# A change to a kernel

A Trainium2 kernel in raw Bass. Each change is traced through the code before it is run; then its result is given, and at the end why.

## The inputs

From the reference program:

~~~python
D_MODEL = 1024
BATCH = 1
SEQ = 512
DEPTH = 2
GRID_W = 64
CTX_LEN = 256
N_MIXERS = 2
D_FF = 4 * D_MODEL
N_MOD = 6
NORM_EPS = 1e-6
MLA_HEADS = 8
MLA_NOPE = 128
MLA_ROPE = 64
MLA_V = 128
MLA_Q_RANK = 384
MLA_KV_RANK = 256
ROPE_BASE = 10000.0
Q_BLOCK = 128
GLA_HEADS = 4
GLA_DK = D_MODEL // 2 // GLA_HEADS
GLA_DV = D_MODEL // GLA_HEADS
GLA_GATE_RANK = 16
GLA_TAU = 16.0
GLA_CHUNK = 64
N_MIXERS_2 = 4
DN_ALPHA = (2.0 * DEPTH) ** 0.25
DN_BETA = (8.0 * DEPTH) ** -0.25
LN_EPS = 1e-5
GDN_HEADS = 8
GDN_DK = D_MODEL // GDN_HEADS
GDN_DV = D_MODEL // GDN_HEADS
GDN_CONV = 4
GDN_CHUNK = 64
RET_HEADS = 4
RET_DK = D_MODEL // RET_HEADS
RET_DV = 2 * D_MODEL // RET_HEADS
RET_CHUNK = 128
RET_ROPE_BASE = 10000.0
GMLP_CHUNK = 128
GMLP_WIDTH = 2 * D_MODEL
GMLP_GROUPS = 8
SB_HEADS = 16
SB_DH = D_MODEL // SB_HEADS
SB_BLOCK = 128
FFN_HIDDEN = ((8 * D_MODEL // 3 + 255) // 256) * 256
FFN_CONV = 3
F32 = jnp.float32
_drawn_inputs = setup_inputs
def setup_inputs(seed=0):
    out = dict(first_inputs(seed))
    for name, value in second_inputs(seed + 1).items():
        if name != "x":
            out[name + "_2"] = value
    return out
def setup_inputs(seed=0):
    import zlib
    import numpy as np
    out = dict(_drawn_inputs(seed))
    spreads = {}
    factors = {'mla_g_q': 8.0,
     'mla_g_kv': 5.35,
     'gla_b_gate': 3.069,
     'gla_g_o': 51.139,
     'cond_b_2': 34.928,
     'ada_b_2': 4.539,
     'ffn_conv_b_2': 8.0,
     'gdn_norm_w_2': 21.352}
    for name, (base, spread) in spreads.items():
        noise = np.random.default_rng([zlib.crc32(name.encode()), seed]).standard_normal(out[name].shape)
        drawn = base * np.exp(spread * noise) if base else spread * noise
        out[name] = jnp.asarray(drawn.astype(out[name].dtype))
    for name, factor in factors.items():
        out[name] = (out[name] * factor).astype(out[name].dtype)
    return out
~~~

## The kernel

This version passes the check below. Parts that the changes do not touch are left out, as marked.

~~~python
import numpy as np
import concourse.bass as bass
from concourse import mybir
from contextlib import ExitStack
ACT = mybir.ActivationFunctionType
ALU = mybir.AluOpType
F32 = mybir.dt.float32
U32 = mybir.dt.uint32
XY = mybir.AxisListType.XY
P = 128
D = 1024
DB = D // P
CTX, SEQ = 256, 512
T = CTX + SEQ
HALF = T // 2
FF = 4096
FFB = FF // P
HID = 2816
HIDB = HID // P
MLA_H, NOPE, ROPE, Q_RANK, KV_RANK = 8, 128, 64, 384, 256
GLA_H, GLA_DV, GATE_RANK = 4, 256, 16
GDN_H = 8
RET_H, RET_DV = 4, 512
ALPHA = (2.0 * 2) ** 0.25
QT, KT = T // P, T // P
LT = SEQ // P
LEVELS = [1, 2, 4, 8, 16, 32, 64]
VEC = {}
# ... lines 29 to 40 left out
VEC_TILES = _rows // P
STAGES = [
# ... lines 43 to 49 left out
    ("ret_head", 4, 4, 12), ("ret_out", 1, 4, 8),
    ("ffn1_up", 11, 2, 2), ("ffn1_down", 4, 2, 2),
]
GROUP0, UNIT0, GROUPS, UNITS = {}, {}, {}, {}
_g = _u = 0
for _s, _n, _gi, _ui in STAGES:
    GROUP0[_s], UNIT0[_s], GROUPS[_s], UNITS[_s] = _g, _u, _gi, _ui
    _g, _u = _g + _n * _gi, _u + _n * _ui
    assert _gi % 2 == 0 and _ui % 2 == 0
MOD_W = 256
MOD_Q = DB // 2
MOD_CHUNKS = 6 * D // MOD_W
MOD_IT, MOD_UNIT = MOD_CHUNKS // 4, MOD_CHUNKS // 8
MOD_AT = 512 - 96
NORMS = {}
_b = 0
for _k, (_s, _n) in enumerate([
    ("h0", 8), ("cq", 3), ("ckv", 2), ("y0", 8), ("h0m", 8), ("y0m", 8),
    ("h1", 8), ("y1", 8), ("h1m", 8), ("y1m", 8),
    ("ln0", 8), ("ln0f", 8), ("ln1", 8), ("ln1f", 8),
]):
    NORMS[_s] = (_k, _b, _n)
    _b += _n
class Steps:
    def __init__(self, eng, sem):
        self.eng, self.sem, self.n, self.it, self.per, self.local = eng, sem, 0, None, 0, 0
    def did(self, ins):
        ins.then_inc(self.sem, 1)
        if self.it is None:
            self.n += 1
        else:
            self.local += 1
    def settle(self):
        v = self.n if self.it is None else self.it * self.per + (self.n + self.local)
        self.eng.wait_ge(self.sem, v)
    def enter(self, it, per):
        self.it, self.per, self.local = it, per, 0
    def leave(self, iterations):
        assert self.local == self.per, (self.local, self.per)
        self.n, self.it = self.n + iterations * self.per, None
def first_and_second_block(nc, A, out):
    ctx = ExitStack()
    with ctx:
        def sb(name, shape, dt=F32):
            return ctx.enter_context(nc.sbuf_tensor(name, shape, dt))
        def sem(name):
            return ctx.enter_context(nc.semaphore(name))
# ... lines 97 to 100 left out
        base_tab = sb("base_tab", [P, 2 * P])
        ident, ones = base_tab[:, 0:P], base_tab[:, P:2 * P]
        tab = sb("tab", [P, 2048])
        cols = sb("cols", [P, VEC_TILES, P])
        cs = sb("cs", [P, DB, 3])
# ... lines 106 to 108 left out
        sq = sb("sq", [P, 2, T])
        rstd = sb("rstd", [P, T])
        gate1 = sb("gate1", [P, DB, 2, GATE_RANK])
        gate2 = sb("gate2", [GATE_RANK, 2, P])
# ... lines 113 to 116 left out
        acc = ctx.enter_context(nc.psum_tensor("acc", [P, 2, 2, 512], F32))
        sc = ctx.enter_context(nc.psum_tensor("sc", [P, 2, 2, 512], F32))
        at = [0]
        def carve(*shape):
            n = int(np.prod(shape))
            a = arena[:, at[0]:at[0] + n]
            at[0] += n
            assert at[0] <= FFB * T, at[0]
            if len(shape) == 1:
                return a
            names = " ".join(f"a{i}" for i in range(len(shape)))
            return a.rearrange(f"p ({names}) -> p {names}", **{f"a{i}": s for i, s in enumerate(shape)})
# ... lines 129 to 203 left out
        r_raw = carve(2, 2, SEQ)
        r_sqr = r_raw.rearrange("p a b n -> p (a b) n")
        r_tmp = carve(2, SEQ)
        r_rot = carve(2, 2, SEQ)
        r_v = carve(LT, RET_DV)
        r_gate = carve(4, SEQ)
        r_s = carve(LT, SEQ)
        r_o = carve(4, SEQ)
        r_out = carve(16, SEQ)
        mod_w = tab[:, 0:1024].rearrange("p (s k n) -> p s k n", s=2, k=2)
        mod_acc = tab[:, 1024:2048].rearrange("p (s v n) -> p s v n", s=2, v=2)
        mod_psum = sc[:, 1, 1, :]
        rot2, dup, rotdup = tab[:, 0:P], tab[0:64, P:2 * P], tab[0:64, 2 * P:3 * P]
        rcos, rsin = tab[:, 384:384 + SEQ], tab[:, 896:896 + SEQ]
        keep64, tri_fb = tab[:, 0:T], tab[:, T:T + 2 * P]
        lvl_mask = [tab[:, l * P:(l + 1) * P] for l in range(7)]
        causal, last_row, keep128 = tab[:, 896:1024], tab[:, 1024:1152], tab[:, 1152:1664]
        const_in = sem("const_in")
        x_in = sem("x_in")
        gate1_in, ab_in = sem("gate1_in"), sem("ab_in")
# ... lines 224 to 226 left out
        w_loaded = [sem(f"w_loaded{s}") for s in range(2)]
        w_used = sem("w_used")
        acc_ready = sem("acc_ready")
        acc_free = [sem(f"acc_free{s}") for s in range(2)]
        dve_step, act_step = sem("dve_step"), sem("act_step")
        vec_turned, cols_ready = sem("vec_turned"), sem("cols_ready")
        x_turned, x_moved = sem("x_turned"), sem("x_moved")
        c_ready, e_ready = sem("c_ready"), sem("e_ready")
        ada_done, mod_ready = sem("ada_done"), sem("mod_ready")
        mod_loaded = [sem(f"mod_loaded{s}") for s in range(2)]
        mod_used = [sem(f"mod_used{s}") for s in range(2)]
        mod_summed = sem("mod_summed")
        x_ready = sem("x_ready")
        n_sq, n_used = sem("n_sq"), sem("n_used")
        n_std = sem("n_std")
        n_mul, h_ready = sem("n_mul"), sem("h_ready")
        n_mean, n_cent = sem("n_mean"), sem("n_cent")
        lat_ready, krope_ready = sem("lat_ready"), sem("krope_ready")
        qrope_ready, s_ready = sem("qrope_ready"), sem("s_ready")
        p_max, p_exp, p_ready = sem("p_max"), sem("p_exp"), sem("p_ready")
# ... lines 247 to 258 left out
        def unit(stage, j):
            return acc[:, (UNIT0[stage] + j) % 2]
        def flat(a):
            return a.rearrange("p a n -> p (a n)")
        def halves(a):
            return a.rearrange("p (h n) -> p h n", h=2)
        def chunks(a):
            return a.rearrange("p e (c n) -> p (e c) n", n=P)
        def loaded(eng, stage, it, j):
            g = GROUP0[stage] + j
            eng.wait_ge(w_loaded[g % 2], 16 * (g // 2 + 1) + it * (8 * GROUPS[stage]))
            return g % 2
        def finished(eng, stage, it, j):
            eng.wait_ge(acc_ready, UNIT0[stage] + j + 1 + it * UNITS[stage])
        def emptied(eng, stage, it, j):
            u = UNIT0[stage] + j
            eng.wait_ge(acc_free[u % 2], u // 2 + 1 + it * (UNITS[stage] // 2))
        def claim(eng, stage, it, j):
            u = UNIT0[stage] + j
            if u >= 2:
                eng.wait_ge(acc_free[u % 2], u // 2 + it * (UNITS[stage] // 2))
        def free(ins, stage, j):
            ins.then_inc(acc_free[(UNIT0[stage] + j) % 2], 1)
        def col(name, i):
            t, r, _ = VEC[name]
            return cols[:, t, r + i:r + i + 1]
        def vec(name, i, n):
            t, r, _ = VEC[name]
            return cols[:, t, r + i:r + i + n]
        def dyncol(name, i):
            t, r, _ = VEC[name]
            return cols[:, t, bass.ds(i + r, 1)]
        def piece(phase, it, i, q, by=1):
            return by * ((MOD_CHUNKS * phase + i) * (MOD_Q // 2) + q // 2 + 1) + it * (by * MOD_IT * MOD_Q // 2)
        rows = lambda a: a.rearrange("(r p) -> r p", p=P)
        rows2 = lambda a: a.rearrange("l (r p) -> (l r) p", p=P)
        rows3 = lambda a: a.rearrange("l i (r p) -> (l i r) p", p=P)
        vec_sources = [
            ("ada_b", rows2(A["ada_b"])), ("c", rows2(A["c"])), ("c_ctx", rows(A["c_ctx"])), ("c_2", rows2(A["c_2"])),
            ("cond_b", rows(A["cond_b_2"])), ("ada_b_2", rows2(A["ada_b_2"])), ("ln_g_2", rows3(A["ln_g_2"])),
            ("norm_g", rows3(A["norm_g"])), ("ln_b_2", rows3(A["ln_b_2"])), ("mla_g_q", rows2(A["mla_g_q"])),
            ("mla_g_kv", rows2(A["mla_g_kv"])), ("gla_b_gate", rows3(A["gla_b_gate"])), ("gla_g_o", rows2(A["gla_g_o"])),
            ("gdn_norm_w", rows(A["gdn_norm_w_2"])), ("conv_w0", rows2(A["ffn_conv_w_2"][0])),
            ("conv_b", rows2(A["ffn_conv_b_2"])), ("conv_w1", rows2(A["ffn_conv_w_2"][1])),
            ("gdn_conv_w", rows2(A["gdn_conv_w_2"])),
        ]
        consts = 16 * (1 + len(vec_sources))
        vec_rows = [max(VEC[n][1] + VEC[n][2] for n, _ in vec_sources if VEC[n][0] == t) for t in range(VEC_TILES)]
        block = ctx.enter_context(nc.Block())
        @block.sync
        def _(sp):
            def slot_free(stage, it, j):
                g = GROUP0[stage] + j
                if g >= 2:
                    sp.wait_ge(w_used, g + it * GROUPS[stage])
                return g % 2
            def load(stage, it, j, src, k, n):
                s = slot_free(stage, it, j)
                dst = wring[s][:, 0:k * n].rearrange("p (k n) -> p k n", k=k)
                sp.dma_start(dst, src).then_inc(w_loaded[s], 16)
            def blocks(w):
                return w.rearrange("(k p) n -> p k n", p=P)
            aw = [blocks(A["ada_w" if l < 2 else "ada_w_2"][l % 2]) for l in range(4)]
            for j in range(4):
                load("ada", 0, j, aw[0][:, :, j * 512:(j + 1) * 512], DB, 512)
            def in_columns(stage, w, n, k):
                wv, its = blocks(w), w.shape[1] // n // 2
                if dict((s, i) for s, i, _, _ in STAGES)[stage] == 1:
                    for j in range(2 * its):
                        load(stage, 0, j, wv[:, :, j * n:(j + 1) * n], k, n)
                    return
                with sp.Fori(0, its) as it:
                    for j in range(2):
                        load(stage, it, j, wv[:, :, bass.ds(it * (2 * n) + j * n, n)], k, n)
            def down(stage, w, k, phase=None):
                wv = blocks(w)
                with sp.Fori(0, 4) as it:
                    for j in range(2):
                        load(stage, it, j, wv[:, :, bass.ds(it * (2 * P) + j * P, P)], k, P)
                        if phase is None:
                            continue
                        for i in range(j * MOD_UNIT, (j + 1) * MOD_UNIT):
                            for q in range(MOD_Q):
                                sp.wait_ge(mod_used[q % 2], piece(phase, it, i, q))
                                sp.dma_start(mod_w[:, q % 2], aw[phase + 1][:, 2 * q:2 * q + 2, bass.ds(
                                    it * (MOD_IT * MOD_W) + i * MOD_W, MOD_W)]).then_inc(mod_loaded[q % 2], 16)
            load("mla_in", 0, 0, blocks(A["mla_w_dq"][0]), DB, Q_RANK)
            load("mla_in", 0, 1, blocks(A["mla_w_dkv"][0]), DB, KV_RANK + ROPE)
            cw = blocks(A["cond_w_2"])
            uq, ukv = blocks(A["mla_w_uq"][0]), blocks(A["mla_w_ukv"][0])
            with sp.Fori(0, MLA_H // 2) as it:
                load("mla_pair", it, 0, uq[:, :, bass.ds(it * 384, 384)], 3, 384)
                load("mla_pair", it, 1, ukv[:, :, bass.ds(it * 512, 512)], 2, 512)
                for j in range(2):
                    load("mla_pair", it, 2 + j, aw[0][:, :, bass.ds(it * 1024 + 2 * D + j * 512, 512)], DB, 512)
                for j in range(2):
                    load("mla_pair", it, 4 + j, cw[:, :, bass.ds(it * 256 + j * P, P)], DB, P)
# ... lines 356 to 359 left out
            w2 = A["gla_w_gate2"][0].rearrange("d r n -> r d n")
            with sp.Fori(0, GLA_H) as it:
                sp.wait_ge(acc_ready, UNIT0["gla_head"] - UNITS["gla_head"] + 8 + it * UNITS["gla_head"])
                sp.dma_start(gate2[:, :, :], w2[:, :, bass.ds(it * P, P)]).then_inc(gate2_in, 16)
                load("gla_head", it, 0, gq[:, :, bass.ds(it * P, P)], DB, P)
                load("gla_head", it, 1, gk[:, :, bass.ds(it * P, P)], DB, P)
# ... lines 366 to 368 left out
            in_columns("mlp1_up", A["mlp_w1"][1], 512, DB)
            sp.wait_ge(g_done, GLA_H + 1)
            down("mlp1_down", A["mlp_w2"][1], FFB, 1)
            gi = blocks(A["gdn_w_in_2"])
            with sp.Fori(0, GDN_H // 2) as it:
                for j in range(4):
                    load("gdn_pair", it, j, gi[:, :, bass.ds(it * 256 + j * D, 256)], DB, 256)
            in_columns("gdn_out", A["gdn_w_out_2"], 512, DB)
            def ffn(i):
                up = blocks(A["ffn_up_2"][i])
                with sp.Fori(0, HIDB // 2) as it:
                    for j in range(2):
                        load(f"ffn{i}_up", it, j, up[:, :, bass.ds(it * 256 + j * HID, 256)], DB, 256)
                if i == 0:
                    sp.wait_ge(d_done, GDN_H // 2 + 1)
                down(f"ffn{i}_down", A["ffn_down_2"][i], HIDB, 2 if i == 0 else None)
            ffn(0)
            ri = blocks(A["ret_w_in_2"])
            with sp.Fori(0, RET_H) as it:
                load("ret_head", it, 0, ri[:, :, bass.ds(it * 256, 256)], DB, 256)
                load("ret_head", it, 1, ri[:, :, bass.ds(it * 256 + D, 256)], DB, 256)
# ... lines 390 to 395 left out
            for t in range(LT):
                sp.wait_ge(o_moved, t + 1)
                sp.dma_start(out[0, t * P:(t + 1) * P, :], o_tok[:, t, :]).then_inc(out_done, 16)
            sp.wait_ge(out_done, 16 * LT)
        @block.tensor
        def _(pe):
            def group(stage, it, j, k, n):
                s = loaded(pe, stage, it, j)
                begun[0] = True
                return wring[s][:, 0:k * n].rearrange("p (k n) -> p k n", k=k)
            begun = [False]
            def mm(o, lhsT, rhs, start, stop):
                ins = pe.matmul(o, lhsT, rhs, start=start, stop=stop)
                if begun[0]:
                    ins.then_inc(w_used, 1)
                    begun[0] = False
                return ins
            def linear(u, w, m, x, n, nk, rows=P, at=0):
                for k in range(nk):
                    if n == T:
                        for h in range(2):
                            last = mm(u[at:at + rows, h, 0:HALF], w[:, k, m:m + rows],
                                      x(k)[:, h * HALF:(h + 1) * HALF], k == 0, k == nk - 1)
                    else:
                        last = mm(u[at:at + rows, 0, 0:n], w[:, k, m:m + rows], x(k), k == 0, k == nk - 1)
                return last
            def square_sum(name, n):
                _, b0, nb = NORMS[name]
                for b in range(nb):
                    pe.wait_ge(n_sq, b0 + b + 1)
                    s = sq[:, (b0 + b) % 2]
                    if n == T:
                        for h in range(2):
                            last = pe.matmul(sc[:, 0, h, 0:HALF], ones, s[:, h * HALF:(h + 1) * HALF],
                                             start=b == 0, stop=b == nb - 1)
                    else:
                        last = pe.matmul(sc[:, 0, 0, 0:n], ones, s[:, 0:n], start=b == 0, stop=b == nb - 1)
                    last.then_inc(n_used, 1)
            def mean_sum(stage):
                for b in range(DB):
                    emptied(pe, stage, *divmod(b, UNITS[stage]))
                    last = pe.matmul(sc[:, 0, 1, :], ones, xT[:, b, CTX:T], start=b == 0, stop=b == DB - 1)
                last.then_inc(n_mean, 1)
            seq_h = lambda k: hT[:, k, CTX:T]
# ... lines 440 to 455 left out
            def modulation(w, m, o, x):
                for k in range(DB):
                    last = mm(o, w[:, k, m * P:(m + 1) * P], x(k), k == 0, k == DB - 1)
                return last
            for j in range(4):
                w = group("ada", 0, j, DB, 512)
                for m in range(4):
                    c = MOD_AT + (4 * j + m) * 2
                    last = modulation(w, m, mod_psum[:, c:c + 2], lambda k: cs[:, k, 0:2])
            last.then_inc(ada_done, 1)
            def mod_sum(phase, it, i, nv):
                pe.wait_ge(mod_used[1], piece(phase, it, i, MOD_Q - 1) + 1)
                for b in range(MOD_W // P):
                    for v in range(nv):
                        c = MOD_AT + (i * (MOD_W // P) + b) * nv + v
                        for s in (v,) if nv == 2 else (0, 1):
                            last = pe.matmul(mod_psum[:, bass.ds(it * (MOD_IT * MOD_W // P * nv) + c, 1)],
                                             mod_acc[:, i % 2, s, b * P:(b + 1) * P], ones[:, 0:1],
                                             start=nv == 2 or s == 0, stop=nv == 2 or s == 1)
                last.then_inc(mod_summed, 1)
            def down(stage, n, h, nk, phase=None, nv=1):
                with pe.Fori(0, 4) as it:
                    for j in range(2):
                        w = group(stage, it, j, nk, P)
                        claim(pe, stage, it, j)
                        for k in range(nk):
                            if n == T:
                                for s in range(2):
                                    last = mm(unit(stage, j)[:, s, 0:HALF], w[:, k, :], h(k)[:, s * HALF:(s + 1) * HALF],
                                              k == 0, k == nk - 1)
                            else:
                                last = mm(unit(stage, j)[:, 0, 0:n], w[:, k, :], h(k), k == 0, k == nk - 1)
                            if phase is not None and (k + 1) % (nk // MOD_UNIT) == 0 and k + 1 < nk:
                                i = (k + 1) // (nk // MOD_UNIT) - 1
                                mod_sum(phase, it, j * MOD_UNIT + i, nv)
                        last.then_inc(acc_ready, 1)
            pe.wait_ge(h_ready, 8)
            w = group("mla_in", 0, 0, DB, Q_RANK)
            for j in range(6):
                if j == 3:
                    w = group("mla_in", 0, 1, DB, KV_RANK + ROPE)
                claim(pe, "mla_in", 0, j)
                linear(unit("mla_in", j), w, (j % 3) * P, all_h, T, DB,
                       rows=P if j < 5 else ROPE).then_inc(acc_ready, 1)
# ... lines 500 to 513 left out
            S = "mla_pair"
            columns = [None]
            with pe.Fori(0, MLA_H // 2) as it:
# ... lines 517 to 542 left out
                def scores(n):
                    e, t = n // QT, n % QT
                    spans = [(0, 0, CTX)] if t < 2 else [(h, h * HALF, HALF) for h in range(2)]
                    for h, k0, w in spans:
                        pe.matmul(sc[:, n % 2, h, 0:w], qn[:, e, t * P:(t + 1) * P], kn[:, e, k0:k0 + w],
                                  start=True, stop=False)
                        last = pe.matmul(sc[:, n % 2, h, 0:w], qr[:, t * P:(t + 1) * P], krope[:, e, k0:k0 + w],
                                         start=False, stop=True)
                    last.then_inc(s_ready, 1)
# ... lines 552 to 574 left out
                for n in range(2 * QT):
                    if n + 1 < 2 * QT:
                        scores(n + 1)
                    weigh(n)
            def out_proj(stage, x, n, nk, per):
                for j in range(8):
                    if j % per == 0:
                        w = group(stage, 0, j // per, nk, per * P)
                    claim(pe, stage, 0, j)
                    linear(unit(stage, j), w, (j % per) * P, x, n, nk).then_inc(acc_ready, 1)
            emptied(pe, "mla_pair", 3, 33)
            out_proj("mla_out", lambda k: attn[:, k, :], T, DB, 4)
            def mlp(i, n, x, h):
                up = f"mlp{i}_up"
                with pe.Fori(0, 4) as it:
                    for j in range(8):
                        if j % 4 == 0:
                            w = group(up, it, j // 4, DB, 512)
                        claim(pe, up, it, j)
                        linear(unit(up, j), w, (j % 4) * P, x, n, DB).then_inc(acc_ready, 1)
                pe.wait_ge(relu_free, 32 * (i + 1) + 2)
                if i == 0:
                    pe.wait_ge(mod_ready, 2)
                    pe.wait_ge(e_ready, 1)
                down(f"mlp{i}_down", n, h, FFB, i, 2 - i)
# ... lines 600 to 612 left out
            S = "gla_head"
# ... lines 614 to 709 left out
            S = "gdn_pair"
# ... lines 711 to 736 left out
                def products(j, left, right, wait=None):
                    claim(pe, S, it, j)
                    for e, c in tiles:
                        t = slice(c * P, (c + 1) * P)
                        last = pe.matmul(unit(S, j)[:, e, t], left[:, e, t], right[:, e, t], start=True, stop=True)
                    last.then_inc(acc_ready, 1)
# ... lines 743 to 799 left out
            def ffn(i):
                up = f"ffn{i}_up"
                with pe.Fori(0, HIDB // 2) as it:
                    for j in range(2):
                        w = group(up, it, j, DB, 256)
                        claim(pe, up, it, j)
                        for b in range(2):
                            for k in range(DB):
                                last = mm(unit(up, j)[:, b, :], w[:, k, b * P:(b + 1) * P], seq_h(k), k == 0, k == DB - 1)
                        last.then_inc(acc_ready, 1)
                emptied(pe, up, HIDB // 2 - 1, 1)
                down(f"ffn{i}_down", SEQ, lambda k: hid2[:, k, :], HIDB, 2 if i == 0 else None)
# ... lines 812 to 818 left out
            S = "ret_head"
# ... lines 820 to 890 left out
        def _(act):
            st = Steps(act, act_step)
            f = act.activation
            def squares(name, src, n, ready=None):
                _, b0, nb = NORMS[name]
                for b in range(nb):
                    if ready is not None:
                        ready(b)
                    if b0 + b >= 2:
                        act.wait_ge(n_used, b0 + b - 1)
                    f(sq[:, (b0 + b) % 2, 0:n], src(b), ACT.Square).then_inc(n_sq, 1)
            def deviation(name, n, width, e=0):
                k, b0, nb = NORMS[name]
                act.wait_ge(n_used, b0 + nb)
                i, o = (sc[:, 0, :, 0:HALF], halves(rstd)) if n == T else (sc[:, 0, 0, 0:n], rstd[:, 0:n])
                f(o, i, ACT.Sqrt, scale=1.0 / width, bias=eps[:, e:e + 1]).then_inc(n_std, 1)
            def affine(l, q, n, mul0):
                for b in range(DB):
                    act.wait_ge(n_mul, mul0 + b + 1)
                    if n == T:
                        f(hT[:, b, 0:CTX], hT[:, b, 0:CTX], ACT.Identity, scale=dcol[:, l, q, b, 1:2],
                          bias=mod[:, l, 24 * (q // 2) + b, 1:2])
                    f(hT[:, b, CTX:T], hT[:, b, CTX:T], ACT.Identity, scale=dcol[:, l, q, b, 0:1],
                      bias=mod[:, l, 24 * (q // 2) + b, 0:1]).then_inc(h_ready, 1)
            def modulate(l, q, x0):
                for b in range(DB):
                    act.wait_ge(x_ready, x0 + b + 1)
                    f(hT[:, b, CTX:T], xT[:, b, CTX:T], ACT.Identity, scale=dcol[:, l, q, b, 0:1],
                      bias=mod[:, l, 24 * (q // 2) + b, 0:1]).then_inc(h_ready, 1)
            def layer_norm_out(l, i, mul0):
                for b in range(DB):
                    act.wait_ge(n_mul, mul0 + b + 1)
                    f(xT[:, b, CTX:T], xT[:, b, CTX:T], ACT.Identity, scale=col("ln_g_2", (2 * l + i) * DB + b),
                      bias=col("ln_b_2", (2 * l + i) * DB + b)).then_inc(x_ready, 1)
            def x_at(b0, seq=False):
                return lambda b: act.wait_ge(x_ready, b0 + b + 1)
            def y_at(stage):
                return lambda b: emptied(act, stage, *divmod(b, UNITS[stage]))
            def const(dst, src, s):
                act.dma_start(dst, src).then_inc(s, 16)
# ... lines 931 to 969 left out
            def mlp(i, n):
                up = f"mlp{i}_up"
                with act.Fori(0, 4) as it:
                    for j in range(8):
                        finished(act, up, it, j)
                        act.wait_ge(relu_free, it * 8 + (32 * i + j + 1))
                        u = unit(up, j)
                        if n == T:
                            ins = f(halves(relu[:, j % 2, :]), u[:, :, 0:HALF], ACT.Relu)
                        else:
                            ins = f(relu[:, j % 2, 0:n], u[:, 0, 0:n], ACT.Relu)
                        free(ins, up, j)
# ... lines 982 to 988 left out
            x_seq = lambda b: xT[:, b, CTX:T]
            squares("y0", y_all, T, y_at("mla_out"))
            deviation("y0", T, D)
            squares("h0m", x_all, T, x_at(0))
            deviation("h0m", T, D)
            act.wait_ge(mod_ready, 2)
            affine(0, 2, T, 8)
            mlp(0, T)
            squares("y0m", y_all, T, y_at("mlp0_down"))
            deviation("y0m", T, D)
            act.wait_ge(mod_summed, 2 + MOD_CHUNKS)
            const(tab[:, 0:1024], A["tab_gla"], tab_in)
            squares("h1", x_all, T, x_at(8))
            deviation("h1", T, D)
            act.wait_ge(mod_ready, 3)
            affine(1, 0, T, 16)
            S = "gla_head"
            with act.Fori(0, GLA_H) as it:
                st.enter(it, 4)
                finished(act, S, it, 0)
                free(f(g_q, unit(S, 0)[:, 0, :], ACT.Copy, scale=P ** -0.5), S, 0)
# ... lines 1010 to 1032 left out
                finished(act, S, it, 17)
                free(f(rstd[:, 0:SEQ], unit(S, 17)[:, 0, :], ACT.Sqrt, scale=1.0 / GLA_DV, bias=eps[:, 0:1]), S, 17)
            st.leave(GLA_H)
            squares("y1", y_seq, SEQ, y_at("gla_out"))
            deviation("y1", SEQ, D)
            squares("h1m", x_seq, SEQ, x_at(16))
            deviation("h1m", SEQ, D)
            affine(1, 2, SEQ, 24)
            mlp(1, SEQ)
            squares("y1m", y_seq, SEQ, y_at("mlp1_down"))
            deviation("y1m", SEQ, D)
            act.wait_ge(mod_summed, 2 + 2 * MOD_CHUNKS)
            const(tab[:, 0:1664], A["tab_gdn"], tab_in)
            act.wait_ge(mod_ready, 4)
            modulate(2, 0, 24)
            act.wait_ge(ab_in, 48)
            f(a_dt[:, 2:3], a_dt[:, 0:1], ACT.Exp).then_inc(d_ga, 1)
            finished(act, "gdn_gate", 0, 1)
            free(f(d_row[:, 0, :], unit("gdn_gate", 1)[0:GDN_H, 0, :], ACT.Sigmoid), "gdn_gate", 1)
            emptied(act, "gdn_gate", 0, 0)
            st.did(f(sq[0:GDN_H, 0, 0:SEQ], rstd[0:GDN_H, 0:SEQ], ACT.Abs))
            st.settle()
            st.did(f(sq[0:GDN_H, 0, 0:SEQ], sq[0:GDN_H, 0, 0:SEQ], ACT.Exp, scale=-1.0))
# ... lines 1056 to 1061 left out
            S = "gdn_pair"
# ... lines 1063 to 1101 left out
            def layer_norm(stage, name, l, i, x0, mul0):
                squares(name, x_seq, SEQ, lambda b: act.wait_ge(n_cent, x0 - 32 + b + 1))
                deviation(name, SEQ, D, 1)
                layer_norm_out(l, i, mul0)
            def ffn(i):
                up = f"ffn{i}_up"
                with act.Fori(0, HIDB // 2) as it:
                    finished(act, up, it, 0)
                    act.wait_ge(f_conv, it * 1 + (HIDB // 2 * i + i + 1))
                    free(f(gpad[:, :, 2:SEQ + 2], unit(up, 0), ACT.Copy), up, 0)
                    act.wait_ge(f_conv, it * 1 + (HIDB // 2 * i + i + 2))
                    f(gsilu, gconv, ACT.Silu).then_inc(f_silu, 1)
# ... lines 1114 to 1120 left out
            S = "ret_head"
# ... lines 1122 to 1143 left out
        def _(dve):
            st = Steps(dve, dve_step)
            tt, ts, stt, cp = dve.tensor_tensor, dve.tensor_scalar, dve.scalar_tensor_tensor, dve.tensor_copy
            MUL, ADD, SUB, MIN, MAX = ALU.mult, ALU.add, ALU.subtract, ALU.min, ALU.max
            def reciprocal_of(name, n):
                k, _, _ = NORMS[name]
                dve.wait_ge(n_std, k + 1)
                st.did(dve.reciprocal(rstd[:, 0:n], rstd[:, 0:n]))
                st.settle()
            def normed(name, n):
                reciprocal_of(name, n)
                for b in range(DB):
                    tt(hT[:, b, T - n:T], xT[:, b, T - n:T], rstd[:, 0:n], MUL).then_inc(n_mul, 1)
            def residual(name, n, l, q):
                reciprocal_of(name, n)
                for b in range(DB):
                    st.did(tt(hT[:, b, T - n:T], hT[:, b, T - n:T], rstd[:, 0:n], MUL))
                st.settle()
                for b in range(DB):
                    if n == T:
                        stt(xT[:, b, 0:CTX], hT[:, b, 0:CTX], dcol[:, l, q, b, 1:2], xT[:, b, 0:CTX], MUL, ADD)
                    stt(xT[:, b, CTX:T], hT[:, b, CTX:T], dcol[:, l, q, b, 0:1], xT[:, b, CTX:T],
                        MUL, ADD).then_inc(x_ready, 1)
# ... lines 1167 to 1173 left out
            dve.wait_ge(cols_ready, 1)
            def modulation(l, i0, i1, nv, src=None):
                if src is None:
                    src = mod_psum[:, MOD_AT:MOD_AT + 48 * nv].rearrange("p (i v) -> p i v", v=nv)
                o = src[:, i0 * DB:i1 * DB]
                for v in range(nv):
                    b = vec("ada_b" if l < 2 else "ada_b_2", 48 * (l % 2) + i0 * DB, (i1 - i0) * DB)
                    st.did(tt(mod[:, l, i0 * DB:i1 * DB, v], o[:, :, v], b, ADD))
                st.settle()
                for q, (m, plus) in enumerate(((1, 1.0), (2, 0.0), (4, 1.0), (5, 0.0))):
                    if not i0 <= m < i1:
                        continue
                    for v in range(nv):
                        src = mod[:, l, m * DB:(m + 1) * DB, v]
                        if l < 2:
                            last = stt(dcol[:, l, q, :, v], src, plus, vec("norm_g", (4 * l + q) * DB, DB), ADD, MUL)
                        else:
                            last = ts(dcol[:, l, q, :, v], src, 1.0, 1.0 if plus else 1.0 / ALPHA, ADD, MUL)
                last.then_inc(mod_ready, 1)
            def mod_chunk(phase, it, i, vs):
                two = len(vs) == 2
                dve.wait_ge(mod_summed, MOD_CHUNKS * phase + i + 1 + it * MOD_IT)
                for q in range(MOD_Q):
                    s = q % 2
                    dve.wait_ge(mod_loaded[s], piece(phase, it, i, q, 16))
                    for kk in range(2):
                        k = 2 * q + kk
                        for j, v in enumerate(vs):
                            a, w = mod_acc[:, i % 2, j if two else kk, :], mod_w[:, s, kk, :]
                            if k == 0 or k == 1 and not two:
                                ins = ts(a, w, cs[:, k, v:v + 1], None, MUL)
                            else:
                                ins = stt(a, w, cs[:, k, v:v + 1], a, MUL, ADD)
                            if kk == 1 and j == len(vs) - 1:
                                ins.then_inc(mod_used[s], 1)
                            elif two and j == 1:
                                st.did(ins)
                        if two and kk == 0:
                            st.settle()
                    dve.wait_ge(mod_used[s], piece(phase, it, i, q) + 1)
            normed("h0", T)
            dve.memset(krope[:, :, :], 0.0).then_inc(krope_ready, 1)
            dve.wait_ge(krope_ready, 1)
            dve.wait_ge(ada_done, 1)
            modulation(0, 0, 2, 2)
            for j in range(5):
                finished(dve, "mla_in", 0, j)
                free(cp(halves(cq[:, j, :] if j < 3 else ckv[:, j - 3, :]), unit("mla_in", j)[:, :, 0:HALF]), "mla_in", j)
            finished(dve, "mla_in", 0, 5)
# ... lines 1223 to 1236 left out
            for name, x, nb, g in (("cq", cq, 3, "mla_g_q"), ("ckv", ckv, 2, "mla_g_kv")):
                reciprocal_of(name, T)
                for b in range(nb):
                    stt(x[:, b, :], x[:, b, :], col(g, b), rstd[:, :], MUL, MUL).then_inc(lat_ready, 1)
            S = "mla_pair"
            scale = (NOPE + ROPE) ** -0.5
            with dve.Fori(0, MLA_H // 2) as it:
                st.enter(it, 1 + 12 * 2)
                for j, o in ((0, qn[:, 0]), (1, qn[:, 1]), (2, qraw), (3, kn[:, 0]), (4, kn[:, 1])):
                    finished(dve, S, it, j)
# ... lines 1247 to 1261 left out
                for n in range(2 * QT + 1):
# ... lines 1263 to 1269 left out
                    if n:
                        nk = 2 if (n - 1) % QT < 2 else KT
                        u = 10 + 2 * (n - 1)
                        finished(dve, S, it, u)
                        free(cp(probT[:, (n - 1) % 2, 0:nk * P], flat(unit(S, u))[:, 0:nk * P]), S, u)
                    if n < 2 * QT:
                        w = CTX if t < 2 else T
# ... lines 1277 to 1280 left out
                    if n:
                        m, u = n - 1, 11 + 2 * (n - 1)
                        finished(dve, S, it, u)
                        if m < 8:
                            cp(mod[:, 0, bass.ds(it * 8 + (2 * DB + m), 1), :], unit(S, u)[:, 1:2, 0:2])
                        elif m < 10:
                            cp(cs[:, bass.ds(it * 2 + (m - 8), 1), 2:3], unit(S, u)[:, 1:2, 0:1])
                        free(cp(attn[:, bass.ds(it * 2 + m // QT, 1), (m % QT) * P:(m % QT) * P + P],
                                unit(S, u)[:, 0:1, 0:P]), S, u)
            st.leave(MLA_H // 2)
            emptied(dve, S, MLA_H // 2 - 1, 33)
            modulation(0, 2, 6, 2, mod[:, 0])
            dve.wait_ge(mod_ready, 2)
            for s in range(2):
                dve.memset(mod_w[:, s, 0, 0:1], 0.0).then_inc(mod_used[s], 1)
                dve.memset(mod_acc[:, s, 0, 0:1], 0.0).then_inc(mod_summed, 1)
            def out_y(stage, n):
                for j in range(8):
                    finished(dve, stage, 0, j)
                    if n == T:
                        ins = cp(halves(hT[:, j, :]), unit(stage, j)[:, :, 0:HALF])
                    else:
                        ins = cp(hT[:, j, CTX:T], unit(stage, j)[:, 0, :])
                    free(ins, stage, j)
            def mlp(i, n):
                up, down = f"mlp{i}_up", f"mlp{i}_down"
                with dve.Fori(0, 4) as it:
                    for j in range(8):
                        emptied(dve, up, it, j)
                        r = relu[:, j % 2:j % 2 + 1, 0:n]
                        tt(hid[:, bass.ds(it * 8 + j, 1), 0:n], r, r, MUL).then_inc(relu_free, 1)
                dve.wait_ge(e_ready, 1)
                with dve.Fori(0, 4) as it:
                    st.enter(it, MOD_IT * MOD_Q if i == 0 else 0)
                    for j in range(2):
                        for c in range(j * MOD_UNIT, (j + 1) * MOD_UNIT):
                            mod_chunk(i, it, c, ((0, 1), (2,))[i])
                        finished(dve, down, it, j)
                        if n == T:
                            ins = cp(hT[:, bass.ds(it * 2 + j, 1), :].rearrange("p a (h n) -> p (a h) n", h=2),
                                     unit(down, j)[:, :, 0:HALF])
                        else:
                            ins = cp(hT[:, bass.ds(it * 2 + j, 1), CTX:T], unit(down, j)[:, 0:1, :])
                        free(ins, down, j)
                st.leave(4)
                dve.wait_ge(mod_summed, 2 + MOD_CHUNKS * (i + 1))
                modulation(i + 1, 0, 6, 2 - i)
                dve.wait_ge(mod_ready, 3 + i)
# ... lines 1329 to 1340 left out
            S = "gla_head"
            c64 = lambda a: a.rearrange("p (c n) -> p c n", n=64)
            with dve.Fori(0, GLA_H) as it:
                st.enter(it, 19)
                for j in range(3):
                    finished(dve, S, it, 2 + j)
# ... lines 1347 to 1428 left out
            dve.wait_ge(tab_in, 48)
            dve.tensor_tensor_scan(d_row[:, 1, :], keep128[0:GDN_H, :], rstd[0:GDN_H, 0:SEQ], 0.0, MUL, ADD).then_inc(d_rows, 1)
            emptied(dve, "gdn_gate", 0, 1)
            dve.memset(d_S[:, :, :], 0.0).then_inc(d_rows, 1)
# ... lines 1433 to 1447 left out
            S = "gdn_pair"
# ... lines 1449 to 1497 left out
                def level_mask(l):
                    tt(chunks(d_Lm[:, l % 2]), chunks(d_LT), c8(lvl_mask[l]), MUL).then_inc(d_lm, 1)
# ... lines 1500 to 1554 left out
                tt(d_out[:, bass.ds(it * 2, 2), :], d_o, d_z, MUL).then_inc(d_done, 1)
            st.leave(GDN_H // 2)
            def add_residual(stage, l, q, loop, phase=None):
                if not loop:
                    for j in range(8):
                        finished(dve, stage, 0, j)
                        free(stt(xT[:, j, CTX:T], unit(stage, j)[:, 0, :], dcol[:, l, q, j, 0:1], xT[:, j, CTX:T], MUL, ADD), stage, j)
                    return
                with dve.Fori(0, 4) as it:
                    st.enter(it, 0)
                    for j in range(2):
                        if phase:
                            for c in range(j * MOD_UNIT, (j + 1) * MOD_UNIT):
                                mod_chunk(phase, it, c, (2,))
                        finished(dve, stage, it, j)
                        x = xT[:, bass.ds(it * 2 + j, 1), CTX:T]
                        free(stt(x, unit(stage, j)[:, 0:1, :], dcol[:, l, q, bass.ds(it * 2 + j, 1), 0], x, MUL, ADD), stage, j)
                st.leave(4)
                if phase:
                    dve.wait_ge(mod_summed, 2 + MOD_CHUNKS * (phase + 1))
                    modulation(phase + 1, 0, 6, 1)
                    dve.wait_ge(mod_ready, 3 + phase)
            def layer_norm(name, i):
                dve.wait_ge(n_mean, i + 1)
                for b in range(DB):
                    stt(xT[:, b, CTX:T], sc[:, 0, 1, :], -1.0 / D, xT[:, b, CTX:T], MUL, ADD).then_inc(n_cent, 1)
                reciprocal_of(name, SEQ)
                for b in range(DB):
                    tt(xT[:, b, CTX:T], xT[:, b, CTX:T], rstd[:, 0:SEQ], MUL).then_inc(n_mul, 1)
            def ffn(i):
                up = f"ffn{i}_up"
                dve.memset(gpad[:, :, 0:2], 0.0).then_inc(f_conv, 1)
                with dve.Fori(0, HIDB // 2) as it:
                    st.enter(it, 2 * 2)
                    emptied(dve, up, it, 0)
                    for tap in (2, 0, 1):
                        for b in range(2):
# ... lines 1592 to 1595 left out
                            else:
                                ins = stt(gconv[:, b, :], s, w, gconv[:, b, :], MUL, ADD)
                            if tap == 1 and b == 1:
                                ins.then_inc(f_conv, 1)
                            elif tap == 1:
                                pass
                            else:
# ... lines 1603 to 1617 left out
            S = "ret_head"
# ... lines 1619 to 1692 left out
    last = np.zeros((P, P), f)
# ... lines 1694 to 1705 left out
INPUTS = ["x", "c", "ctx", "c_ctx", "ada_w", "ada_b", "norm_g", "mlp_w1", "mlp_w2", "mla_w_dq", "mla_g_q", "mla_w_uq",
# ... lines 1707 to 1710 left out
def kernel(**inputs):
# ... lines 1712 to 1719 left out
    for name, a in given.items():
        arrays[f"in_{name}"] = a
        A[name] = nc.dram_tensor(f"in_{name}", a.shape, _mybir.dt.from_np(a.dtype), kind="ExternalInput").ap()
    out = nc.dram_tensor("out_0", (1, SEQ, D), _mybir.dt.float32, kind="ExternalOutput").ap()
# ... lines 1724 to 1727 left out
~~~

## The check

Each version is built for the chip and then run in the instruction-level simulator with its race detector on. The run must end, and the outputs must be finite and agree with the reference within bounds. A version can fail by a data race, a semaphore race, a deadlock, NaN or inf, wrong values, a read of memory that it has not written, or a refusal by the build. The simulator fills memory that was never written with NaN and refuses most reads of bytes that still belong to an earlier tile.

## Change 1, to the kernel above

~~~diff
--- before.py
+++ after.py
@@ -56,9 +56,9 @@
     GROUP0[_s], UNIT0[_s], GROUPS[_s], UNITS[_s] = _g, _u, _gi, _ui
     _g, _u = _g + _n * _gi, _u + _n * _ui
     assert _gi % 2 == 0 and _ui % 2 == 0
-MOD_W = 256
-MOD_Q = DB // 2
-MOD_CHUNKS = 6 * D // MOD_W
+MOD_SLOTS, MOD_Q = 4, 2
+MOD_K = DB // MOD_Q
+MOD_CHUNKS = 6 * DB
 MOD_IT, MOD_UNIT = MOD_CHUNKS // 4, MOD_CHUNKS // 8
 MOD_AT = 512 - 96
 NORMS = {}
@@ -210,8 +210,9 @@
         r_s = carve(LT, SEQ)
         r_o = carve(4, SEQ)
         r_out = carve(16, SEQ)
-        mod_w = tab[:, 0:1024].rearrange("p (s k n) -> p s k n", s=2, k=2)
-        mod_acc = tab[:, 1024:2048].rearrange("p (s v n) -> p s v n", s=2, v=2)
+        mod_w = [a.rearrange("p (k n) -> p k n", k=MOD_K)
+                 for a in (tab[:, 0:512], tab[:, 512:1024], tab[:, 1024:1536], rstd[:, 0:512])]
+        mod_acc = tab[:, 1536:2048].rearrange("p (s v n) -> p s v n", s=2, v=2)
         mod_psum = sc[:, 1, 1, :]
         rot2, dup, rotdup = tab[:, 0:P], tab[0:64, P:2 * P], tab[0:64, 2 * P:3 * P]
         rcos, rsin = tab[:, 384:384 + SEQ], tab[:, 896:896 + SEQ]
@@ -233,8 +234,8 @@
         x_turned, x_moved = sem("x_turned"), sem("x_moved")
         c_ready, e_ready = sem("c_ready"), sem("e_ready")
         ada_done, mod_ready = sem("ada_done"), sem("mod_ready")
-        mod_loaded = [sem(f"mod_loaded{s}") for s in range(2)]
-        mod_used = [sem(f"mod_used{s}") for s in range(2)]
+        mod_loaded = [sem(f"mod_loaded{s}") for s in range(MOD_SLOTS)]
+        mod_used = [sem(f"mod_used{s}") for s in range(MOD_SLOTS)]
         mod_summed = sem("mod_summed")
         x_ready = sem("x_ready")
         n_sq, n_used = sem("n_sq"), sem("n_used")
@@ -288,8 +289,11 @@
         def dyncol(name, i):
             t, r, _ = VEC[name]
             return cols[:, t, bass.ds(i + r, 1)]
-        def piece(phase, it, i, q, by=1):
-            return by * ((MOD_CHUNKS * phase + i) * (MOD_Q // 2) + q // 2 + 1) + it * (by * MOD_IT * MOD_Q // 2)
+        def mod_slot(i, q):
+            return (MOD_Q * i + q) % MOD_SLOTS
+        def piece(phase, it, i, by=1):
+            a = MOD_SLOTS // MOD_Q
+            return by * ((MOD_CHUNKS * phase + i) // a + 1) + it * (by * MOD_IT // a)
         rows = lambda a: a.rearrange("(r p) -> r p", p=P)
         rows2 = lambda a: a.rearrange("l (r p) -> (l r) p", p=P)
         rows3 = lambda a: a.rearrange("l i (r p) -> (l i r) p", p=P)
@@ -332,6 +336,8 @@
                         load(stage, it, j, wv[:, :, bass.ds(it * (2 * n) + j * n, n)], k, n)
             def down(stage, w, k, phase=None):
                 wv = blocks(w)
+                if phase is not None:
+                    sp.wait_ge(n_mul, (16, 32, 40)[phase])
                 with sp.Fori(0, 4) as it:
                     for j in range(2):
                         load(stage, it, j, wv[:, :, bass.ds(it * (2 * P) + j * P, P)], k, P)
@@ -339,9 +345,10 @@
                             continue
                         for i in range(j * MOD_UNIT, (j + 1) * MOD_UNIT):
                             for q in range(MOD_Q):
-                                sp.wait_ge(mod_used[q % 2], piece(phase, it, i, q))
-                                sp.dma_start(mod_w[:, q % 2], aw[phase + 1][:, 2 * q:2 * q + 2, bass.ds(
-                                    it * (MOD_IT * MOD_W) + i * MOD_W, MOD_W)]).then_inc(mod_loaded[q % 2], 16)
+                                s = mod_slot(i, q)
+                                sp.wait_ge(mod_used[s], piece(phase, it, i))
+                                sp.dma_start(mod_w[s], aw[phase + 1][:, MOD_K * q:MOD_K * (q + 1), bass.ds(
+                                    it * (MOD_IT * P) + i * P, P)]).then_inc(mod_loaded[s], 16)
             load("mla_in", 0, 0, blocks(A["mla_w_dq"][0]), DB, Q_RANK)
             load("mla_in", 0, 1, blocks(A["mla_w_dkv"][0]), DB, KV_RANK + ROPE)
             cw = blocks(A["cond_w_2"])
@@ -464,14 +471,12 @@
                     last = modulation(w, m, mod_psum[:, c:c + 2], lambda k: cs[:, k, 0:2])
             last.then_inc(ada_done, 1)
             def mod_sum(phase, it, i, nv):
-                pe.wait_ge(mod_used[1], piece(phase, it, i, MOD_Q - 1) + 1)
-                for b in range(MOD_W // P):
-                    for v in range(nv):
-                        c = MOD_AT + (i * (MOD_W // P) + b) * nv + v
-                        for s in (v,) if nv == 2 else (0, 1):
-                            last = pe.matmul(mod_psum[:, bass.ds(it * (MOD_IT * MOD_W // P * nv) + c, 1)],
-                                             mod_acc[:, i % 2, s, b * P:(b + 1) * P], ones[:, 0:1],
-                                             start=nv == 2 or s == 0, stop=nv == 2 or s == 1)
+                pe.wait_ge(mod_used[mod_slot(i, MOD_Q - 1)], piece(phase, it, i) + 1)
+                for v in range(nv):
+                    for s in (v,) if nv == 2 else (0, 1):
+                        last = pe.matmul(mod_psum[:, bass.ds(it * (MOD_IT * nv) + (MOD_AT + i * nv + v), 1)],
+                                         mod_acc[:, i % 2, s, :], ones[:, 0:1],
+                                         start=nv == 2 or s == 0, stop=nv == 2 or s == 1)
                 last.then_inc(mod_summed, 1)
             def down(stage, n, h, nk, phase=None, nv=1):
                 with pe.Fori(0, 4) as it:
@@ -485,9 +490,9 @@
                                               k == 0, k == nk - 1)
                             else:
                                 last = mm(unit(stage, j)[:, 0, 0:n], w[:, k, :], h(k), k == 0, k == nk - 1)
-                            if phase is not None and (k + 1) % (nk // MOD_UNIT) == 0 and k + 1 < nk:
-                                i = (k + 1) // (nk // MOD_UNIT) - 1
-                                mod_sum(phase, it, j * MOD_UNIT + i, nv)
+                            i, rest = divmod(k + 1, nk // MOD_UNIT)
+                            if phase is not None and rest == 0 and i <= MOD_UNIT:
+                                mod_sum(phase, it, j * MOD_UNIT + i - 1, nv)
                         last.then_inc(acc_ready, 1)
             pe.wait_ge(h_ready, 8)
             w = group("mla_in", 0, 0, DB, Q_RANK)
@@ -995,8 +1000,8 @@
             affine(0, 2, T, 8)
             mlp(0, T)
             squares("y0m", y_all, T, y_at("mlp0_down"))
+            act.wait_ge(mod_summed, 2 + MOD_CHUNKS)
             deviation("y0m", T, D)
-            act.wait_ge(mod_summed, 2 + MOD_CHUNKS)
             const(tab[:, 0:1024], A["tab_gla"], tab_in)
             squares("h1", x_all, T, x_at(8))
             deviation("h1", T, D)
@@ -1040,8 +1045,8 @@
             affine(1, 2, SEQ, 24)
             mlp(1, SEQ)
             squares("y1m", y_seq, SEQ, y_at("mlp1_down"))
+            act.wait_ge(mod_summed, 2 + 2 * MOD_CHUNKS)
             deviation("y1m", SEQ, D)
-            act.wait_ge(mod_summed, 2 + 2 * MOD_CHUNKS)
             const(tab[:, 0:1664], A["tab_gdn"], tab_in)
             act.wait_ge(mod_ready, 4)
             modulate(2, 0, 24)
@@ -1194,23 +1199,22 @@
                 two = len(vs) == 2
                 dve.wait_ge(mod_summed, MOD_CHUNKS * phase + i + 1 + it * MOD_IT)
                 for q in range(MOD_Q):
-                    s = q % 2
-                    dve.wait_ge(mod_loaded[s], piece(phase, it, i, q, 16))
-                    for kk in range(2):
-                        k = 2 * q + kk
+                    s = mod_slot(i, q)
+                    dve.wait_ge(mod_loaded[s], piece(phase, it, i, 16))
+                    for kk in range(MOD_K):
                         for j, v in enumerate(vs):
-                            a, w = mod_acc[:, i % 2, j if two else kk, :], mod_w[:, s, kk, :]
+                            k = MOD_K * q + kk
+                            a, w = mod_acc[:, i % 2, j if two else kk % 2, :], mod_w[s][:, kk, :]
                             if k == 0 or k == 1 and not two:
                                 ins = ts(a, w, cs[:, k, v:v + 1], None, MUL)
                             else:
                                 ins = stt(a, w, cs[:, k, v:v + 1], a, MUL, ADD)
-                            if kk == 1 and j == len(vs) - 1:
-                                ins.then_inc(mod_used[s], 1)
-                            elif two and j == 1:
-                                st.did(ins)
-                        if two and kk == 0:
+                        if kk == MOD_K - 1:
+                            ins.then_inc(mod_used[s], 1)
+                            dve.wait_ge(mod_used[s], piece(phase, it, i) + 1)
+                        elif two or kk % 2:
+                            st.did(ins)
                             st.settle()
-                    dve.wait_ge(mod_used[s], piece(phase, it, i, q) + 1)
             normed("h0", T)
             dve.memset(krope[:, :, :], 0.0).then_inc(krope_ready, 1)
             dve.wait_ge(krope_ready, 1)
@@ -1291,8 +1295,9 @@
             emptied(dve, S, MLA_H // 2 - 1, 33)
             modulation(0, 2, 6, 2, mod[:, 0])
             dve.wait_ge(mod_ready, 2)
+            for s in range(MOD_SLOTS):
+                dve.memset(mod_w[s % 3][:, s // 3, 0:1], 0.0).then_inc(mod_used[s], 1)
             for s in range(2):
-                dve.memset(mod_w[:, s, 0, 0:1], 0.0).then_inc(mod_used[s], 1)
                 dve.memset(mod_acc[:, s, 0, 0:1], 0.0).then_inc(mod_summed, 1)
             def out_y(stage, n):
                 for j in range(8):
@@ -1311,7 +1316,7 @@
                         tt(hid[:, bass.ds(it * 8 + j, 1), 0:n], r, r, MUL).then_inc(relu_free, 1)
                 dve.wait_ge(e_ready, 1)
                 with dve.Fori(0, 4) as it:
-                    st.enter(it, MOD_IT * MOD_Q if i == 0 else 0)
+                    st.enter(it, MOD_IT * MOD_Q * (3, 1)[i])
                     for j in range(2):
                         for c in range(j * MOD_UNIT, (j + 1) * MOD_UNIT):
                             mod_chunk(i, it, c, ((0, 1), (2,))[i])
@@ -1561,7 +1566,7 @@
                         free(stt(xT[:, j, CTX:T], unit(stage, j)[:, 0, :], dcol[:, l, q, j, 0:1], xT[:, j, CTX:T], MUL, ADD), stage, j)
                     return
                 with dve.Fori(0, 4) as it:
-                    st.enter(it, 0)
+                    st.enter(it, MOD_IT * MOD_Q if phase else 0)
                     for j in range(2):
                         if phase:
                             for c in range(j * MOD_UNIT, (j + 1) * MOD_UNIT):
~~~

### Trace

1. The hunks in order.
 - Constants: `MOD_SLOTS, MOD_Q = 4, 2`, `MOD_K` = 4, `MOD_CHUNKS` = 48, hence `MOD_IT` = 12 and `MOD_UNIT` = 6. `MOD_W` goes.
 - Buffers: `mod_w` becomes four 512-column slots, three in `tab[:, 0:1536]` and one in `rstd[:, 0:512]`. `mod_acc` shrinks to `tab[:, 1536:2048]`.
 - Semaphores: four each of `mod_loaded` and `mod_used`.
 - Helpers: new `mod_slot`, new `piece`.
 - SP `down`: a wait on `n_mul` of 16, 32 or 40, then DMAs of [128, 4, 128].
 - PE `mod_sum`: one 128-column block per chunk. PE `down`: a new rule for where sums fall.
 - ACT: two `mod_summed` waits move ahead of `deviation`.
 - DVE: `mod_chunk` over `MOD_K`, new seed memsets, new `st.enter` counts in `mlp` and `add_residual`.

2. Slots and counts. Global chunk g = 48·phase + 12·it + i uses slot (2i+q)%4. Since 12 and 48 are even, slot parity follows g: even g uses slots 0 and 1, odd g slots 2 and 3. `piece` gives (48·phase+i)//2+1+6·it = g//2+1.
 - g=0: `mod_used[0] >= 1`, met by the seed. Load wait is 16.
 - g=1: slot 2, `>= 1`.
 - g=2: slot 0 again, `>= 2`, so chunk 0 was used.
 - it=1, i=0: 1+6 = 7, which is seed plus chunks 0,2,..,10. Load wait 16+96 = 112 = 16·7.
 - g=47, q=1: slot 95%4 = 3, piece 6+18 = 24, and 24 loads of 16 make 384.
 - Phase 1, g=48: piece 25, seed plus 24 uses.
 Each slot has one DMA in flight, so partial DMA increments cannot mix. Exact.

3. `mod_acc` reuse. `dve.wait_ge(mod_summed, MOD_CHUNKS * phase + i + 1 + it * MOD_IT)` asks for g+1. Two seeds plus sums through chunk g-2 make 2+(g-1) = g+1, so buffer i%2 is free. PE waits `mod_used[mod_slot(i, MOD_Q - 1)]` to `piece+1`, the use of the second half. Both halves are then complete, since VectorE is a strict FIFO (Trainium skill, TensorE page, queue depths) and `mod_chunk` waits after each q.

4. Same-engine read after write in `mod_chunk`. The `if kk == MOD_K - 1` stands at the kk level, after the j loop.
 - Two vectors: kk 0, 1, 2 each `st.did(ins)` on j=1 and settle; kk 3 increments `mod_used[s]` and waits. j=0 precedes j=1 in the FIFO.
 - One vector: kk 0 and 1 write accumulators 0 and 1 independently; kk 1 settles; kk 2 and 3 read them; kk 3 increments and waits.
 The Trainium skill's Vector page warns that the DRAIN alone does not protect such a read. A semaphore wait stands before every one here.
 First writes: k==0, or k==1 for one vector, take `ts`; q=1 starts at k=4 and accumulates. Nothing unwritten is read.

5. Step counts. Two vectors: 3 per q, 2 q, 12 chunks = 72 = `MOD_IT * MOD_Q * 3`. One vector: only kk=1 counts, giving 24, which matches both `(3, 1)[1]` and the `add_residual` value for phase 2. With phase None it is 0. The `leave` assertion holds.

6. Placement of PE sums. nk=32: 32//6 = 5, so sums at k+1 = 5,10,..,30 with i=1..6. nk=22: 22//6 = 3, at 3,..,18; at 21 i=7 is refused by `i <= MOD_UNIT`. Six per half, 12 per trip, 48 per phase. Columns: 416 + (12·it+i)·nv + v, topping at 416+47·2+1 = 511, and `modulation` reads the same (i v) layout. DRAM columns reach 3·1536+11·128+128 = 6144 = 6·D. For nv=1 the pair s=0 start, s=1 stop is adjacent, so nothing else in that bank clears its bits between.

7. Can the engines lock? DVE takes six chunks, then `finished(down)`. PE issues its six sums before the last matmul's `acc_ready`. SP loads the half's weight block before that half's pieces, so PE never waits for weights queued behind pieces it must itself release. SP's wait for 16 `n_mul` needs h0m only, whose inputs were loaded earlier; 32 needs h1m, and 40 needs ln0, both before the corresponding up projection runs. `in_columns("mlp1_up", ...)` also precedes its `down`. No cycle.

8. Slot 3 in `rstd`: is it free at the first DMA? `n_mul` counts h0 8, h0m 16 (`affine(0, 2, T, 8)` confirms), h1 24, h1m 32 (`affine(1, 2, SEQ, 24)`), ln0 40. Each threshold is the last `tt` that reads `rstd` before that stage, or later than it. GLA's ACT writes of `rstd` and the gate work lie before 32 and 40 in program dependencies. No printed `mlp` or `ffn` line uses `rstd`; parts of `ffn` are left out and settle nothing.

9. Who overwrites `rstd` next? Phase 0: `deviation("y0m", T, D)` now follows `act.wait_ge(mod_summed, 2 + MOD_CHUNKS)`. The 50th count follows PE's wait on the last slot-3 use, so DMA and DVE reads are over. Phase 1 is likewise at 98. `squares` beforehand touches only `sq`. Phase 2: the next `deviation` follows ACT's `n_cent` waits, and DVE issues those after `dve.wait_ge(mod_summed, 2 + MOD_CHUNKS * (phase + 1))` in `add_residual`. Ordered in all three.

10. The seed for slot 3 is `mod_w[0][:, 1, 0:1]`, that is `tab` column 128, inside slot 0. The slot-0 DMA's own wait, `mod_used[0] >= 1`, is met by the memset for s=0. Does the s=3 memset race with that DMA? The `sp.wait_ge(n_mul, 16)` stands before the loop. The h0m `tt` instructions come after the memsets on the same FIFO, with settles between, so the count 16 implies the memset is done. Closed by that wait.

11. The widened DMA target `tab[:, 1024:1536]`. In phase 0 old rotary columns to 1408 are dead once the pair loop is emptied. GLA's table spans 0:1024. In phase 2, `last_row` and part of `keep128` lie there; `d_done` and `n_mul` 40 both precede, and 40 lies behind PE's `mean_sum`, so PE's earlier reads have finished. `const(tab[:, 0:1664], ...)` overlaps `mod_acc` at 1536:1664, but ACT issues it after 96 sums.

12. Legality: a [128,4,128] DMA pairs with an equally shaped source; `rstd` is 768 wide; new SBUF operands start at partition 0; four semaphores are added and no SBUF. Leftover uses of `MOD_W` on omitted lines cannot be seen.

13. No fault was found. The riskiest access is the DMA into `rstd[:, 0:512]`, closed before by the `n_mul` waits and after by the moved `mod_summed` waits; the seed in slot 0 is closed by the same `n_mul` wait. The forecast is a pass.

Verdict before the run: it passes the check (chance of passing: 84 in 100).

### Result

The version passed the check.

## Why change 1 passed

A near version deadlocked:

~~~text
DeadlockException: Deadlock detected!
simulate(): machine quiescent with 5 timeline(s) still parked — deadlock:
  Core 0: DVE waits for PE, PE waits for DVE.
  The program has branches, so an instruction said to be still to come may never run.
  Core 0: DVE is stuck at I-9754 (FusedRegOps, just before kernel.py:1576): acc_ready (Sem111) is 546 and must be >= 547. PE I-3987 (Matmult, kernel.py:415) would add 1, but comes 3 instructions after I-9579, where PE is stuck; 25 more instructions would add to it.
[cut]
~~~

From that version to this one:

~~~diff
--- before.py
+++ after.py
@@ -491,7 +491,7 @@
                             else:
                                 last = mm(unit(stage, j)[:, 0, 0:n], w[:, k, :], h(k), k == 0, k == nk - 1)
-                            if phase is not None and (k + 1) % (nk // MOD_UNIT) == 0 and k + 1 < nk:
-                                i = (k + 1) // (nk // MOD_UNIT) - 1
-                                mod_sum(phase, it, j * MOD_UNIT + i, nv)
+                            i, rest = divmod(k + 1, nk // MOD_UNIT)
+                            if phase is not None and rest == 0 and i <= MOD_UNIT:
+                                mod_sum(phase, it, j * MOD_UNIT + i - 1, nv)
                         last.then_inc(acc_ready, 1)
             pe.wait_ge(h_ready, 8)
~~~

The easiest place to break is where PE puts the sums inside a `down` half. DVE runs only that half's six chunks and then `finished(dve, stage, it, j)`, so PE must ask for no more than six before its `acc_ready` increment. `i <= MOD_UNIT` holds that. With `MOD_UNIT` = 6 and nk = 32 the spacing is 5: sums at 5 to 30, six. With nk = 22 (`HIDB`) it is 3: multiples up to 21, and 21 gives i = 7, refused.

The near version's `k + 1 < nk` admits 21, since 21 < 22. In half j = 0 that gives `mod_sum` chunk 6, which DVE computes only after `finished`. PE then waits on `mod_used` for DVE, and DVE waits on `acc_ready` for PE.

The message shows this pair: `acc_ready` is 546 and must be 547, and the Matmult that adds it comes 3 instructions after PE's stuck one. That fits the `mod_used` wait, two sum matmuls (nv = 1) and the closing k = 21 matmul. The stuck half is likely the first of `ffn0_down`; the message does not name it. The rule comes from the code and the message.

The trace in hindsight. The forecast was right. Step 6 decided it, "at 21 i=7 is refused by `i <= MOD_UNIT`", and step 7 turned it into freedom from a cycle: six sums before `acc_ready`, six chunks before `finished`. Step 8 leaned on partly omitted `ffn` lines for `rstd`, and step 12 left possible uses of `MOD_W` on omitted lines open. The pass settles both for the simulator: no missing name and no race was reported. It settles nothing about the chip.

To carry over. When producer chunks and consumer sums are interleaved with a loop of another length, count the sums for each loop length, a non-multiple included, and compare with the chunks the producer finishes before its own wait on that consumer.
